# A change to a kernel

A Trainium2 kernel in Tile. Each change is traced through the code before it is run; then its result is given, and at the end why.

## The inputs

From the reference program:

~~~python
D_MODEL = 1024
BATCH = 1
SEQ = 512
DEPTH = 1
MIX_WIDTH = D_MODEL
MOBA_WIDTH = MIX_WIDTH // 2
MOBA_HEAD_DIM = 64
MOBA_HEADS = MOBA_WIDTH // MOBA_HEAD_DIM
MOBA_BLOCK = 256
MOBA_TOPK = 3
QUERY_CHUNK = 128
GDN_WIDTH = MIX_WIDTH - MOBA_WIDTH
GDN_HEAD_DIM = 128
GDN_HEADS = GDN_WIDTH // GDN_HEAD_DIM
GDN_CONV = 4
GDN_CHUNK = 64
IN_SPLITS = (MOBA_WIDTH,) * 4 + (GDN_WIDTH,) * 4 + (GDN_HEADS, GDN_HEADS)
IN_WIDTH = sum(IN_SPLITS)
RMS_EPS = 1e-6
NEG_INF = -1e30
CHUNK = 64
EPS = 1e-6
LRU_WIDTH = D_MODEL
LRU_HEADS = 8
LRU_HEAD_DIM = LRU_WIDTH // LRU_HEADS
LRU_CONV = 4
LRU_C = 8.0
CONV_WIDTH = D_MODEL
CONV_GROUPS = 8
CONV_K = 3
N_BRANCHES = 2
IN_COLS = 2 * LRU_WIDTH + 3 * CONV_WIDTH + N_BRANCHES * D_MODEL
PEER_HEADS = 8
PEER_NKEYS = 128
PEER_N = PEER_NKEYS * PEER_NKEYS
PEER_DKEY = 256
PEER_HALF = PEER_DKEY // 2
PEER_TOPK = 16
PEER_BLOCK = 128
_drawn_inputs = setup_inputs
def setup_inputs(seed=0):
    out = dict(first_inputs(seed))
    for name, value in second_inputs(seed + 1).items():
        if name != "x":
            out[name + "_2"] = value
    return out
def setup_inputs(seed=0):
    import zlib
    import numpy as np
    out = dict(_drawn_inputs(seed))
    spreads = {}
    factors = {'norm1_g_2': 2.831,
     'conv_a_b_2': 15.427,
     'b_a_2': 64.0,
     'b_x_2': 64.0,
     'norm2_g_2': 26.392,
     'final_g_2': 8.077}
    for name, (base, spread) in spreads.items():
        noise = np.random.default_rng([zlib.crc32(name.encode()), seed]).standard_normal(out[name].shape)
        drawn = base * np.exp(spread * noise) if base else spread * noise
        out[name] = __import__('jax').numpy.asarray(drawn.astype(out[name].dtype))
    for name, factor in factors.items():
        out[name] = (out[name] * factor).astype(out[name].dtype)
    return out
~~~

## The kernel

This version passes the check below. Parts that the changes do not touch are left out, as marked.

~~~python
from contextlib import ExitStack
import numpy as np
import concourse.bass as bass
import concourse.tile as tile
from concourse import mybir
F32 = mybir.dt.float32
F32R = mybir.dt.float32r
I32 = mybir.dt.int32
BF16 = mybir.dt.bfloat16
U32 = mybir.dt.uint32
AF = mybir.ActivationFunctionType
OP = mybir.AluOpType
AX = mybir.AxisListType
PSUM = bass.MemoryType.PSUM
T = 512
KD = 8
NEG = -1.0e30
DIST_MASK = 1.0e32
C_ID, C_U, C_M = 0, 128, 256
LEVELS = [1, 2, 4, 8, 16, 32, 64]
C_DIST = C_M + 128 * len(LEVELS)
C_IOTA = C_DIST + 512
C_W = C_IOTA + 128
def make_const():
# ... lines 25 to 28 left out
    for n, b in enumerate(LEVELS):
        blk = (p[:, None] // (2 * b)) == (p[None, :] // (2 * b))
# ... lines 31 to 37 left out
VEC = {}
# ... lines 39 to 41 left out
    VEC[_n] = (_off, _w)
    _off += _w
VEC_W = _off
# ... lines 45 to 85 left out
class K:
    pass
def first_loads(g, xr):
    nc = g.nc
    g.w0 = wblock_load(g, g.a["w1"][0])
    for k in range(KD):
        nc.sync.dma_start(xr[:, k, :], g.a["xT"][:, k, :])
    nc.sync.dma_start(g.cst, g.a["cst"])
def setup(g, tc, ctx, a):
    nc = tc.nc
    g.nc, g.tc, g.a = nc, tc, a
    g.const = ctx.enter_context(tc.tile_pool(name="const", bufs=1))
    g.wp = ctx.enter_context(tc.tile_pool(name="wp", bufs=WB))
    g.cst = g.const.tile([128, C_W], F32, name="cst")
    g.vec = g.const.tile([128, VEC_W], F32, name="vec")
    nc.sync.dma_start(g.vec, a["vec"])
    g.nhalf = g.const.tile([128, 64], F32, name="nhalf")
    nc.vector.memset(g.nhalf, -0.5)
    g.ones = g.const.tile([128, 1], F32, name="ones")
    nc.vector.memset(g.ones, 1.0)
    g.ident = g.cst[:, C_ID:C_ID + 128]
def vec(g, name, i, n=1):
    o, w = VEC[name]
    return g.vec[:, o + i:o + i + n]
def split(g, hi, lo, src, lo_eng=None):
    nc = g.nc
    nc.scalar.copy(hi, src)
    return (lo_eng or nc.vector).tensor_tensor(out=lo, in0=src, in1=hi.bitcast(F32), op=OP.subtract)
def wblock_load(g, src, k=KD, width=128):
    raw = g.wp.tile([128, k, width], F32, name="wraw", tag="wraw")
    g.nc.sync.dma_start(raw, src)
    return raw
def wblock(g, src, k=KD, width=128, lo_eng=None, ret=False, raw=None):
    nc = g.nc
    if raw is None:
        raw = wblock_load(g, src, k, width)
    hi = g.wp.tile([128, k, width], F32R, name="whi", tag="whi")
# ... lines 123 to 137 stand in the diff
    t = [pool.tile([128, n], F32, name=f"sp{i}") for i in range(4)]
    nc.scalar.activation(t[0], z, AF.Abs)
    nc.scalar.activation(t[1], t[0], AF.Exp, scale=-1.0)
    nc.vector.tensor_scalar(out=t[2], in0=t[1], scalar1=2.0, scalar2=None, op0=OP.add)
    nc.vector.reciprocal(t[2], t[2])
    nc.vector.tensor_tensor(out=t[1], in0=t[1], in1=t[2], op=OP.mult)
    nc.vector.tensor_tensor(out=t[2], in0=t[1], in1=t[1], op=OP.mult)
    nc.vector.tensor_scalar(out=t[3], in0=t[2], scalar1=1.0 / 17, scalar2=None, op0=OP.mult)
    for c in (15, 13, 11, 9, 7, 5, 3):
        nc.vector.scalar_tensor_tensor(t[3], t[3], 1.0 / c, t[2], op0=OP.add, op1=OP.mult)
    nc.vector.tensor_scalar(out=t[3], in0=t[3], scalar1=1.0, scalar2=None, op0=OP.add)
    nc.vector.scalar_tensor_tensor(t[3], t[3], 2.0, t[1], op0=OP.mult, op1=OP.mult)
    nc.vector.scalar_tensor_tensor(out, z, 0.0, t[3], op0=OP.max, op1=OP.add)
def scaled_split(g, hi, lo, x, name):
    nc = g.nc
    for k in range(KD):
        nc.scalar.activation(hi[:, k, :], x[:, k, :], AF.Copy, scale=vec(g, name, k))
        nc.vector.scalar_tensor_tensor(lo[:, k, :], x[:, k, :], vec(g, name, k), hi[:, k, :].bitcast(F32),
                                       op0=OP.mult, op1=OP.subtract)
def rms_sum(g, pool, src):
    nc = g.nc
    acc = pool.tile([128, T], F32, name="sacc", tag="cacc")
    for k in range(KD):
        if k == 0:
            nc.scalar.activation(acc, src(k), AF.Square)
        else:
            s = pool.tile([128, T], F32, name="ssq", tag="cth")
            nc.scalar.activation(s, src(k), AF.Square)
            nc.vector.tensor_tensor(out=acc, in0=acc, in1=s, op=OP.add)
    return acc
def rms_finish(g, pool, acc, rb, rtok, dim=1024, eps=1e-6):
    nc = g.nc
    st = g.pg.tile([128, 512], F32, name="st", tag="pg")
    for tt in range(4):
        nc.tensor.matmul(st[:, tt:tt + 1], acc[:, tt * 128:(tt + 1) * 128], g.ones, start=True, stop=True)
    ms = pool.tile([128, 4], F32, name="ms")
    nc.vector.tensor_scalar(out=ms, in0=st[:, :4], scalar1=1.0 / dim, scalar2=eps, op0=OP.mult, op1=OP.add)
    nc.gpsimd.tensor_tensor(out=rtok, in0=ms, in1=g.nhalf[:, :4], op=OP.pow)
    bc = g.pg.tile([128, 512], F32, name="bc", tag="pg")
    for tt in range(4):
        nc.tensor.transpose(bc[:, tt * 128:(tt + 1) * 128], rtok[:, tt:tt + 1].to_broadcast([128, 128]), g.ident)
# ... lines 179 to 219 stand in the diff
            return v
        def mm(o, l, r):
# ... lines 222 to 231 stand in the diff
            for t in (2, 1, 0):
# ... lines 233 to 280 stand in the diff
                for b in range(4):
                    mm(stp[:, qi * 4 + b:qi * 4 + b + 1], s2[:, b * 128:(b + 1) * 128], g.ones)
            rl2 = R.tile([128, 2, 4], F32, name="rl2")
            f2 = rl2.rearrange("p q b -> p (q b)")
            V.tensor_scalar(out=f2, in0=stp[:, :8], scalar1=1e-6, scalar2=None, op0=OP.add)
            nc.gpsimd.tensor_tensor(out=f2, in0=f2, in1=g.nhalf[:, :8], op=OP.pow)
            rk, rq = rl2[:, 0, :], rl2[:, 1, :]
            fv = R.tile([128, 4], F32, name="fv")
            fa = R.tile([128, 4], F32, name="fa")
            fk = R.tile([128, 4], F32, name="fk")
            fq = R.tile([128, 4], F32, name="fq")
            V.tensor_tensor(out=fv, in0=rk, in1=beta[:, :, h], op=OP.mult)
# ... lines 293 to 368 stand in the diff
                    V.tensor_copy(S2, pS[:, :128])
                else:
                    V.scalar_tensor_tensor(S2, S, el[:, b:b + 1], pS[:, :128], op0=OP.mult, op1=OP.add)
                S = S2
            so = R.tile([128, 4], F32, name="so")
            junk = R.tile([128, 128], F32, name="junk")
            for b in range(4):
                nc.scalar.activation(junk, po[:, b, :], AF.Square, scale=fq[:, b:b + 1], accum_out=so[:, b:b + 1])
            V.tensor_scalar(out=so, in0=so, scalar1=1.0 / 128, scalar2=1e-6, op0=OP.mult, op1=OP.add)
# ... lines 378 to 459 stand in the diff
    nc = g.nc
    V = nc.vector
    g.sp4 = g.const.tile([128, 8], F32, name="sp4")
    g.nsp4 = g.const.tile([128, 8], F32, name="nsp4")
    g.bh = g.const.tile([128, 16], F32, name="bh")
    with tc.tile_pool(name="lc", bufs=1) as P:
        o, w = VEC["lam"]
        nl = P.tile([128, 8], F32, name="nl")
        V.tensor_scalar(out=nl, in0=g.vec[:, o:o + 8], scalar1=-1.0, scalar2=None, op0=OP.mult)
        softplus(g, P, g.sp4, nl, 8)
    V.tensor_scalar(out=g.nsp4, in0=g.sp4, scalar1=-4.0, scalar2=None, op0=OP.mult)
    V.tensor_scalar(out=g.sp4, in0=g.sp4, scalar1=4.0, scalar2=None, op0=OP.mult)
    o, w = VEC["ba"]
    V.tensor_scalar(out=g.bh, in0=g.vec[:, o:o + 16], scalar1=0.5, scalar2=None, op0=OP.mult)
def block2(g, xr):
    nc, tc = g.nc, g.tc
    V = nc.vector
    with ExitStack() as ctx:
        P = ctx.enter_context(tc.tile_pool(name="b2", bufs=1, reuse_waits="tile"))
        R = ctx.enter_context(tc.tile_pool(name="b2r", bufs=2, reuse_waits="tile"))
        pb = g.pg
# ... lines 481 to 483 left out
        xhi = P.tile([128, 8, T], F32R, name="xhi")
        xlo = P.tile([128, 8, T], F32R, name="xlo")
        scaled_split(g, xhi, xlo, xr, "n1")
        rb = P.tile([128, T], F32, name="rb")
        rtok = P.tile([128, 4], F32, name="rtok")
        blk = [0]
        ahead = []
        def emit_tile():
            w = wblock(g, g.a["w2"][blk[0]])
            blk[0] += 1
            return proj_tile(g, w, xhi, xlo)
        def next_tile():
            return ahead.pop(0) if ahead else emit_tile()
        ssum = rms_sum(g, R, lambda k: xr[:, k, :])
        ahead += [emit_tile() for _ in range(2)]
        rms_finish(g, R, ssum, rb, rtok)
        mhi = P.tile([128, 8, T], F32R, name="mhi")
        mlo = P.tile([128, 8, T], F32R, name="mlo")
        def scaled(nm, out=None, half=False):
# ... lines 503 to 508 left out
        for i in range(8):
# ... lines 510 to 537 left out
            V.tensor_tensor_scan(hs, av, ti, 0.0, op0=OP.mult, op1=OP.add)
            ga = scaled("ga")
            g2 = t("g2")
            nc.scalar.activation(g2, ga, AF.Square)
            V.tensor_scalar(out=g2, in0=g2, scalar1=GC, scalar2=1.0, op0=OP.mult, op1=OP.add)
            nc.gpsimd.tensor_tensor(out=g2, in0=g2, in1=ga, op=OP.mult)
            nc.scalar.activation(g2, g2, AF.Tanh, scale=GS)
            V.scalar_tensor_tensor(g2, g2, 1.0, ga, op0=OP.add, op1=OP.mult)
# ... lines 546 to 550 left out
            nc.gpsimd.tensor_tensor(out=vb, in0=vb, in1=rb, op=OP.mult)
            V.tensor_tensor(out=cb[:, 2:2 + T], in0=next_tile(), in1=vb, op=OP.mult)
            bw = lambda k: vec(g, "cbw", i * 3 + k)
            yb = t("yb")
            nc.scalar.activation(yb, cb[:, 2:2 + T], AF.Copy, scale=bw(2))
            for k in (1, 0):
                V.scalar_tensor_tensor(yb, cb[:, k:k + T], bw(k), yb, op0=OP.mult, op1=OP.add)
            nc.gpsimd.tensor_tensor(out=yb, in0=yb, in1=bb, op=OP.mult)
            ma = scaled("ma", half=True)
            nc.scalar.activation(ma, ma, AF.Tanh)
            V.scalar_tensor_tensor(ma, ma, 1.0, hs, op0=OP.add, op1=OP.mult)
            mb = scaled("mb", half=True)
            nc.scalar.activation(mb, mb, AF.Tanh)
            V.scalar_tensor_tensor(mb, mb, 1.0, yb, op0=OP.add, op1=OP.mult)
            V.scalar_tensor_tensor(ma, ma, 0.5, mb, op0=OP.mult, op1=OP.add)
            nc.scalar.activation(mhi[:, i, :], ma, AF.Copy, scale=0.5)
            V.scalar_tensor_tensor(mlo[:, i, :], ma, 0.5, mhi[:, i, :].bitcast(F32), op0=OP.mult, op1=OP.subtract)
        for k in range(KD):
            ps = proj_tile(g, wblock(g, g.a["wo2"][k]), mhi, mlo)
            V.tensor_tensor(out=xr[:, k, :], in0=ps, in1=xr[:, k, :], op=OP.add)
GT = [0]
DT = [1, 2, 3]
ND = len(DT) * 128
TB = 32
NEXP = 128
START = [0]
for _a in range(8):
# ... lines 578 to 584 stand in the diff
    L = g.L
    pt = g.pg
    g.xtok = {tt: L.tile([128, 1024], F32, name=f"xtok{tt}") for tt in GT}
    g.xnt = {tt: L.tile([128, 1024], F32, name=f"xnt{tt}") for tt in GT}
    g.xhi = L.tile([128, 8, T], F32R, name="xhi")
    g.xlo = L.tile([128, 8, T], F32R, name="xlo")
    g.idxf = L.tile([128, 4, 128], F32, name="idxf")
    g.wgt = L.tile([128, 4, 128], F32, name="wgt")
    with ExitStack() as c2:
        P = c2.enter_context(tc.tile_pool(name="pq", bufs=1, reuse_waits="tile"))
        R = c2.enter_context(tc.tile_pool(name="pqr", bufs=2, reuse_waits="tile"))
        rank = P.tile([128, NCAND, 32], BF16, name="rank")
        nc.gpsimd.tensor_copy(rank, g.cst[:, C_IOTA:C_IOTA + NCAND, None].to_broadcast([128, NCAND, 32]))
        sk = P.tile([128, 16, 128], F32, name="sk")
        nc.sync.dma_start(sk, g.a["sk"])
        rb = P.tile([128, T], F32, name="rb")
        rtok = P.tile([128, 4], F32, name="rtok")
        rms_stats(g, R, lambda k: xr[:, k, :], rb, rtok)
        for k in range(KD):
            xn = R.tile([128, T], F32, name="xn")
            V.scalar_tensor_tensor(xn, xr[:, k, :], vec(g, "n2", k), rb, op0=OP.mult, op1=OP.mult)
            split(g, g.xhi[:, k, :], g.xlo[:, k, :], xn)
            for tt in GT:
                ps = pt.tile([128, 512], F32, name="tp", tag="pg")
                nc.tensor.transpose(ps[:, :128], xn[:, tt * 128:(tt + 1) * 128], g.ident)
                nc.scalar.copy(g.xnt[tt][:, k * 128:(k + 1) * 128], ps[:, :128])
        for h in range(8):
            val = R.tile([128, 4, 2, 16], F32, name="val")
            ind = R.tile([128, 4, 2, 16], U32, name="ind")
            for e in range(2):
                hp = 2 * h + e
                ps = proj_tile(g, wblock(g, g.a["wq"][hp]), g.xhi, g.xlo)
                qT = R.tile([128, T], F32, name="qT")
                nc.scalar.copy(qT, ps)
                ps = pt.tile([128, 512], F32, name="scp", tag="pg")
                for tt in range(4):
                    nc.tensor.matmul(ps[:, tt * 128:(tt + 1) * 128], qT[:, tt * 128:(tt + 1) * 128], sk[:, hp, :],
                                     start=True, stop=True)
                sc = R.tile([128, 4, 128], F32, name="sc")
                nc.scalar.copy(sc, ps.rearrange("p (a b) -> p a b", a=4))
# ... lines 625 to 665 left out
                ps = pt.tile([128, 512], F32, name="xp", tag="pg")
# ... lines 667 to 670 left out
    V = g.nc.vector
    n = x.shape[-1]
    y = pool.tile([128, 128], F32, name="t16")
    V.max(out=v[:, 0:8], in_=x)
    V.max_index(out=i[:, 0:8], in_max=v[:, 0:8], in_values=x)
    V.match_replace(out=y[:, :n], in_to_replace=v[:, 0:8], in_values=x, imm_value=-3.0e38)
    V.max(out=v[:, 8:16], in_=y[:, :n])
    V.max_index(out=i[:, 8:16], in_max=v[:, 8:16], in_values=y[:, :n])
def gate_matrix(g, gd):
    nc, tc = g.nc, g.tc
    V = nc.vector
    nb = 0
    with tc.tile_pool(name="peg", bufs=2, reuse_waits="tile") as R:
        iota = R.tile([128, 128, 4], BF16, name="iota", bufs=1)
        nc.gpsimd.tensor_copy(iota, g.cst[:, C_IOTA:C_IOTA + 128, None].to_broadcast([128, 128, 4]))
        for m, tt in enumerate(DT):
# ... lines 687 to 691 left out
            wT = R.tile([128, 128], F32, name="wT")
# ... lines 693 to 698 left out
            for b in range(128 // TB):
                stage = R.tile([128, 128, TB], F32, name="stage")
                for q in range(TB // 4):
# ... lines 702 to 706 left out
                    A = R.tile([128, 4, 128], F32, name="A")
# ... lines 708 to 717 left out
def peer_experts(g, out, xr, gd):
    nc, tc = g.nc, g.tc
    V = nc.vector
    NB = ND // TB
    with ExitStack() as ctx:
        P = ctx.enter_context(tc.tile_pool(name="pe", bufs=1, reuse_waits="tile"))
        R = ctx.enter_context(tc.tile_pool(name="per", bufs=2, reuse_waits="tile"))
        pu = g.ps2
        pa = ctx.enter_context(tc.tile_pool(name="pa", bufs=1, reuse_waits="tile", space=PSUM))
# ... lines 727 to 729 left out
        for tt in GT:
# ... lines 731 to 763 left out
        done = 0
        acc = [[pa.tile([128, 512], F32, name=f"acc{m}{e}") for e in range(2)] for m in range(len(DT))]
        c0 = DT[0] * 128
        for m, tt in enumerate(DT):
# ... lines 768 to 776 left out
        for n in range(NEXP + LAG):
            if n < NEXP:
                uh, ul, last = wblock(g, g.a["uT"][n], ret=True)
# ... lines 780 to 788 left out
            if i % 4 == 0:
                gt = R.tile([128, NB, 4, TB], F32, name="gate")
# ... lines 791 to 795 left out
            split(g, ch, cl, act)
# ... lines 797 to 800 left out
            x = split(g, vh, vl, vr, V if n < NEXP else nc.gpsimd)
            if n >= NEXP:
                last = x
            for m in range(len(DT)):
                ts = slice(m * 128, (m + 1) * 128)
                for l, r in ((ch, vh), (ch, vl), (cl, vh)):
                    for e in range(2):
                        es = slice(e * 512, (e + 1) * 512)
                        nc.tensor.matmul(acc[m][e], l[:, ts], r[:, es], start=False, stop=i == NEXP - 1 and l is cl)
            spent += 8 if n < NEXP else 4
            with tc.issue_after(last.ins):
                while done < min(len(steps), len(steps) * spent // (total - 40)):
                    f, s, i = steps[done]
                    f(s, i)
                    done += 1
        for m, tt in enumerate(DT):
            h = R.tile([128, 1024], F32, name="h", tag="row", bufs=3)
            for e in range(2):
                nc.scalar.copy(h[:, e * 512:(e + 1) * 512], acc[m][e])
            finish(h, tt)
def body(tc, a, out):
    nc = tc.nc
    g = K()
    with ExitStack() as ctx:
        setup(g, tc, ctx, a)
        g.xp = ctx.enter_context(tc.tile_pool(name="xp", bufs=1))
        xr = g.xp.tile([128, 8, T], F32, name="xr", tag="xr")
# ... lines 828 to 835 stand in the diff
            g.act = ctx.enter_context(tc.tile_pool(name="act", bufs=RUN, reuse_waits="tile"))
            peer_query(g, xr)
            gd = D.tile([ND // TB, 128, 128 * TB], F32, name="gd")
            gate_matrix(g, gd)
        peer_experts(g, out, xr, gd)
def kernel(**inputs):
    import concourse.bacc as bacc
    from concourse.bass_utils import run_bass_kernel_spmd
    nc = bacc.Bacc("TRN2", target_bir_lowering=False, num_devices=1)
    arrays = host(inputs)
    aps = {n: nc.dram_tensor(n, a.shape, mybir.dt.from_np(a.dtype), kind="ExternalInput").ap() for n, a in arrays.items()}
    out = nc.dram_tensor("out", (T, 1024), F32, kind="ExternalOutput").ap()
# ... lines 848 to 851 left out
~~~

## The check

Each version is built for the chip and then run in the instruction-level simulator with its race detector on. The run must end, and the outputs must be finite and agree with the reference within bounds. A version can fail by a data race, a semaphore race, a deadlock, NaN or inf, wrong values, a read of memory that it has not written, or a refusal by the build. The simulator fills memory that was never written with NaN and refuses most reads of bytes that still belong to an earlier tile. Tile gives a tile its slot at its first write; tiles of one tag take their slots in the order in which the code first writes them, while other ready work may be reordered; a deadlock over slots is found when the kernel is built. The race detector takes semaphore waits and drains, with what follows from them, as order. Queue order serves between TensorE's matmuls and transposes, except in the row-tile case below; on another engine it does not order a compute instruction's write after an earlier compute instruction's read, whatever the distance. It also counts as data races, when nothing orders them, two engines on one PSUM bank and 32-partition quadrant, reads included; two matmuls from different row tiles of one tiling mode into one bank and quadrant; and two Pool instructions in which different Q7 cores both read or both write the same 16 partitions, the cores being counted from each operand's start partition. A wait on an engine's compute instruction covers its earlier compute instructions. Most reads of SBUF or PSUM bytes last written under another tensor's name are refused, padding included.

## Change 1, to the kernel above

~~~diff
--- before.py
+++ after.py
@@ -123,15 +123,19 @@
     lo = g.wp.tile([128, k, width], F32R, name="wlo", tag="wlo")
     last = split(g, hi, lo, raw, lo_eng or nc.gpsimd)
     return (hi, lo, last) if ret else (hi, lo)
-def mm3(g, out, whi, wlo, xhi, xlo, ks):
+def mm3_steps(g, out, whi, wlo, xhi, xlo, ks):
     nc = g.nc
     ps = [(w, x, k) for w, x in ((whi, xhi), (wlo, xhi), (whi, xlo)) for k in ks]
     for j, (w, x, k) in enumerate(ps):
         nc.tensor.matmul(out, w(k), x(k), start=j == 0, stop=j == len(ps) - 1)
-def proj_tile(g, w, xhi, xlo):
+        yield
+def mm3(*args):
+    for _ in mm3_steps(*args):
+        pass
+def proj_tile(g, w, xhi, xlo, ks=range(KD)):
     ps = g.pmm.tile([128, 512], F32, name="mm", tag="mm")
     hi, lo = w
-    mm3(g, ps, lambda k: hi[:, k, :], lambda k: lo[:, k, :], lambda k: xhi[:, k, :], lambda k: xlo[:, k, :], range(KD))
+    mm3(g, ps, lambda k: hi[:, k, :], lambda k: lo[:, k, :], lambda k: xhi[:, k, :], lambda k: xlo[:, k, :], ks)
     return ps
 def softplus(g, pool, out, z, n):
     nc = g.nc
@@ -179,41 +183,25 @@
     nc.scalar.copy(rb, bc)
 def rms_stats(g, pool, src, rb, rtok):
     rms_finish(g, pool, rms_sum(g, pool, src), rb, rtok)
+FILL = 6
+LAGT = 30
+NCH = {"g": 2, "a": 1}
+CINB = 1
 def block1(g, xr):
     nc, tc = g.nc, g.tc
     V = nc.vector
     with ExitStack() as ctx:
         P = ctx.enter_context(tc.tile_pool(name="b1", bufs=1, reuse_waits="tile"))
         R = ctx.enter_context(tc.tile_pool(name="b1r", bufs=2, reuse_waits="tile"))
-        pg = g.pg
         xhi = P.tile([128, 8, T], F32R, name="xhi")
         xlo = P.tile([128, 8, T], F32R, name="xlo")
-        scaled_split(g, xhi, xlo, xr, "npre")
         rb = P.tile([128, T], F32, name="rb")
         rtok = P.tile([128, 4], F32, name="rtok")
-        blk = [0]
-        ahead = []
-        def emit_tile():
-            w = wblock(g, g.a["w1"][blk[0]], raw=None if blk[0] else g.w0)
-            blk[0] += 1
-            return proj_tile(g, w, xhi, xlo)
-        def next_tile():
-            return ahead.pop(0) if ahead else emit_tile()
-        ssum = rms_sum(g, R, lambda k: xr[:, k, :])
-        ahead += [emit_tile() for _ in range(2)]
-        rms_finish(g, R, ssum, rb, rtok)
-        gate = P.tile([128, 8], F32, name="gate")
-        nc.sync.dma_start(gate, g.a["gate"])
-        nea = P.tile([128, 4], F32, name="nea")
-        nc.scalar.activation(nea, gate[:, 0:4], AF.Exp)
-        V.tensor_scalar(out=nea, in0=nea, scalar1=-1.0, scalar2=None, op0=OP.mult)
-        o, w = VEC["convw"]
-        convw = P.tile([128, 48], F32, name="convwh")
-        V.tensor_scalar(out=convw, in0=g.vec[:, o:o + w], scalar1=0.5, scalar2=None, op0=OP.mult)
-        mixed = P.tile([128, 8, T], F32, name="mixed")
-        t4 = lambda nm, tag=None, bufs=1: R.tile([128, 4, 128], F32, name=nm, tag=tag or nm, bufs=bufs)
-        def four(fn):
-            ps = pg.tile([128, 512], F32, name="f4", tag="pg")
+        mixed = None
+        fl = lambda t: t.rearrange("p a b -> p (a b)")
+        t4 = lambda nm, tag=None, bufs=2: R.tile([128, 4, 128], F32, name=nm, tag=tag or nm, bufs=bufs)
+        def four(fn, tag="pg"):
+            ps = g.pg.tile([128, 512], F32, name="f4", tag=tag)
             v = ps.rearrange("p (b t) -> p b t", b=4)
             for b in range(4):
                 fn(v[:, b, :], b)
@@ -222,10 +210,18 @@
             nc.tensor.matmul(o, l, r, start=True, stop=True)
         mask = lambda n: g.cst[:, None, C_M + 128 * n:C_M + 128 * (n + 1)].to_broadcast([128, 4, 128])
         idb = g.ident[:, None, :].to_broadcast([128, 4, 128])
-        def conv_silu(ci, nm):
-            cin = R.tile([128, 3 + T], F32, name="cin", tag="cin")
+        res = {}
+        def tile_mm(i):
+            w = wblock(g, g.a["w1"][i], raw=None if i else g.w0)
+            ps = g.pmm.tile([128, 512], F32, name="mm", tag="mm")
+            yield from mm3_steps(g, ps, lambda k: w[0][:, k, :], lambda k: w[1][:, k, :], lambda k: xhi[:, k, :],
+                                 lambda k: xlo[:, k, :], range(KD))
+            res["ps"] = ps
+        def conv_silu(i, ci, nm, key):
+            yield from tile_mm(i)
+            cin = R.tile([128, 3 + T], F32, name="cin", tag="cin", bufs=CINB)
             nc.gpsimd.memset(cin[:, 0:3], 0.0)
-            V.tensor_tensor(out=cin[:, 3:3 + T], in0=next_tile(), in1=rb, op=OP.mult)
+            V.tensor_tensor(out=cin[:, 3:3 + T], in0=res["ps"], in1=rb, op=OP.mult)
             w = lambda t: convw[:, ci * 4 + t:ci * 4 + t + 1]
             acc = R.tile([128, T], F32, name="acc", tag="cacc")
             nc.scalar.activation(acc, cin[:, 3:3 + T], AF.Copy, scale=w(3))
@@ -233,48 +229,35 @@
                 V.scalar_tensor_tensor(acc, cin[:, t:t + T], w(t), acc, op0=OP.mult, op1=OP.add)
             th = R.tile([128, T], F32, name="th", tag="cth")
             nc.scalar.activation(th, acc, AF.Tanh)
-            dst = R.tile([128, 4, 128], F32, name=nm, tag=nm)
+            dst = t4(nm)
             V.scalar_tensor_tensor(dst.rearrange("p b t -> p (b t)"), th, 1.0, acc, op0=OP.add, op1=OP.mult)
-            return dst
-        heads = [[conv_silu(4, "dk"), conv_silu(0, "dq"), conv_silu(8, "dv")]]
-        wba = P.tile([128, 8, 8], F32, name="wba")
-        nc.sync.dma_start(wba, g.a["wba"])
-        wbh = P.tile([128, 8, 8], F32R, name="wbh")
-        wbl = P.tile([128, 8, 8], F32R, name="wbl")
-        split(g, wbh, wbl, wba)
-        beta = P.tile([128, 4, 4], F32, name="beta")
-        gl_ = P.tile([128, 4, 4], F32, name="gl_")
-        z = P.tile([128, 4, 4], F32, name="z")
-        ps = pg.tile([128, 512], F32, name="bap", tag="pg")
-        for tt in range(4):
-            ts = slice(tt * 128, (tt + 1) * 128)
-            mm3(g, ps[:, tt * 8:tt * 8 + 8], lambda k: xhi[:, k, ts], lambda k: xlo[:, k, ts], lambda k: wbh[:, k, :],
-                lambda k: wbl[:, k, :], range(KD))
-        ba = ps[:, :32].rearrange("p (a b) -> p a b", a=4)
-        rt3 = rtok[:, :, None].to_broadcast([128, 4, 4])
-        V.tensor_tensor(out=beta, in0=ba[:, :, 0:4], in1=rt3, op=OP.mult)
-        V.tensor_tensor(out=z, in0=ba[:, :, 4:8], in1=rt3, op=OP.mult)
-        V.tensor_tensor(out=z, in0=z, in1=gate[:, None, 4:8].to_broadcast([128, 4, 4]), op=OP.add)
-        fl = lambda t: t.rearrange("p a b -> p (a b)")
-        nc.scalar.activation(beta, beta, AF.Tanh, scale=0.5)
-        V.tensor_scalar(out=beta, in0=beta, scalar1=0.5, scalar2=0.5, op0=OP.mult, op1=OP.add)
-        softplus(g, P, fl(gl_), fl(z), 16)
-        V.tensor_tensor(out=gl_, in0=gl_, in1=nea[:, None, :].to_broadcast([128, 4, 4]), op=OP.mult)
-        ps = pg.tile([128, 512], F32, name="gcp", tag="pg")
-        nc.tensor.matmul(ps[:, :16], g.cst[:, C_U:C_U + 128], fl(gl_), start=True, stop=True)
-        nc.tensor.matmul(ps[:, 16:32], g.ones.to_broadcast([128, 128]), fl(gl_), start=True, stop=True)
-        gc = P.tile([128, 4, 4], F32, name="gc")
-        ngc = P.tile([128, 4, 4], F32, name="ngc")
-        egc = P.tile([128, 4, 4], F32, name="egc")
-        egl = P.tile([128, 4, 4], F32, name="egl")
-        V.tensor_copy(fl(gc), ps[:, :16])
-        V.tensor_scalar(out=fl(ngc), in0=ps[:, :16], scalar1=-1.0, scalar2=None, op0=OP.mult)
-        nc.scalar.activation(egc, gc, AF.Exp)
-        V.tensor_tensor(out=fl(egl), in0=ps[:, 16:32], in1=fl(gc), op=OP.subtract)
-        nc.scalar.activation(egl, egl, AF.Exp)
+            res[key] = dst
+        def attn_in(i, nm, scale, key):
+            yield from tile_mm(i)
+            t = R.tile([128, T], F32, name=nm)
+            V.scalar_tensor_tensor(t, res["ps"], scale, rb, op0=OP.mult, op1=OP.mult)
+            res[key] = t
+        def gate_in(i, k):
+            yield from tile_mm(i)
+            zh = R.tile([128, T], F32, name="zh", tag="cacc")
+            V.scalar_tensor_tensor(zh, res["ps"], 0.5, rb, op0=OP.mult, op1=OP.mult)
+            th = R.tile([128, T], F32, name="zt", tag="cth")
+            nc.scalar.activation(th, zh, AF.Tanh)
+            V.scalar_tensor_tensor(zg[:, k, :], th, 1.0, zh, op0=OP.add, op1=OP.mult)
+            res["z", k] = True
+        def filler():
+            for j in range(4):
+                yield from conv_silu(6 * j, 4 + j, "dk", ("dk", j))
+                yield from conv_silu(6 * j + 1, j, "dq", ("dq", j))
+                yield from conv_silu(6 * j + 2, 8 + j, "dv", ("dv", j))
+                yield from attn_in(6 * j + 3, "qT", 0.125, ("q", j))
+                yield from attn_in(6 * j + 4, "kT", 1.0, ("k", j))
+                yield from attn_in(6 * j + 5, "vT", 1.0, ("v", j))
+            for i, k in enumerate((4, 5, 6, 7, 0, 1, 2, 3)):
+                yield from gate_in(24 + i, k)
         def gdn(h):
-            dk, dq, dv = heads[0] if h == 0 else [conv_silu(c + h, nm) for c, nm in ((4, "dk"), (0, "dq"), (8, "dv"))]
-            stp = pg.tile([128, 512], F32, name="l2p", tag="pg")
+            dk, dq, dv = [res.pop((n, h)) for n in ("dk", "dq", "dv")]
+            stp = g.pg.tile([128, 512], F32, name="l2p", tag="pg")
             for qi, src in enumerate((dk, dq)):
                 s2 = R.tile([128, T], F32, name="s2", tag="cth")
                 nc.scalar.activation(s2, src.rearrange("p b t -> p (b t)"), AF.Square)
@@ -293,76 +276,85 @@
             V.tensor_tensor(out=fa, in0=fv, in1=rk, op=OP.mult)
             V.tensor_tensor(out=fk, in0=fa, in1=egc[:, :, h], op=OP.mult)
             V.tensor_scalar(out=fq, in0=rq, scalar1=128.0 ** -0.5, scalar2=None, op0=OP.mult)
+            yield
             gb = four(lambda o, b: nc.tensor.transpose(o, gc[:, b, h:h + 1].to_broadcast([128, 128]), g.ident))
-            E = t4("E")
+            E = t4("E", bufs=1)
             nc.scalar.activation(E, gb, AF.Exp)
             dec = t4("dec")
             for b in range(4):
                 nc.scalar.activation(dec[:, b, :], gb[:, b, :], AF.Abs, bias=ngc[:, b, h:h + 1])
             nc.scalar.activation(dec, dec, AF.Exp, scale=-1.0)
-            qd = t4("qd", bufs=2)
+            qd = t4("qd")
             nc.gpsimd.tensor_tensor(out=qd, in0=dq, in1=E, op=OP.mult)
             el = R.tile([128, 4], F32, name="el")
             nc.gpsimd.tensor_copy(el, E[:, :, 127])
+            yield
             ps = four(lambda o, b: mm(o, dk[:, b, :], dk[:, b, :]))
             A = t4("A")
             for b in range(4):
                 V.scalar_tensor_tensor(A[:, b, :], ps[:, b, :], fa[:, b:b + 1], dec[:, b, :], op0=OP.mult, op1=OP.mult)
+            A1 = t4("A1", "Ab")
+            nc.gpsimd.tensor_tensor(out=A1, in0=A, in1=mask(0), op=OP.mult)
+            D = t4("D")
+            nc.gpsimd.tensor_tensor(out=D, in0=idb, in1=A1, op=OP.subtract)
+            yield
             ps = four(lambda o, b: mm(o, dk[:, b, :], dq[:, b, :]))
-            it = t4("it", bufs=2)
+            it = t4("it")
             V.tensor_tensor(out=it, in0=ps, in1=dec, op=OP.mult)
             nc.gpsimd.tensor_tensor(out=it, in0=it, in1=g.cst[:, None, C_U:C_U + 128].to_broadcast([128, 4, 128]), op=OP.mult)
+            yield
             ps = four(lambda o, b: nc.tensor.transpose(o, dk[:, b, :], g.ident))
             kb = t4("kb")
-            kd = t4("kd", bufs=2)
+            kd = t4("kd")
             V.tensor_tensor(out=kb, in0=ps, in1=fk[:, :, None].to_broadcast([128, 4, 128]), op=OP.mult)
             for b in range(4):
                 nc.scalar.activation(kd[:, b, :], ps[:, b, :], AF.Copy, scale=egl[:, b, h:h + 1])
+            yield
             ps = four(lambda o, b: nc.tensor.transpose(o, dv[:, b, :], g.ident))
             vb = t4("vb")
             for b in range(4):
                 nc.scalar.activation(vb[:, b, :], ps[:, b, :], AF.Copy, scale=fv[:, b:b + 1])
-            A1 = t4("A1", "Ab", 2)
-            nc.gpsimd.tensor_tensor(out=A1, in0=A, in1=mask(0), op=OP.mult)
-            D = t4("D", bufs=2)
-            nc.gpsimd.tensor_tensor(out=D, in0=idb, in1=A1, op=OP.subtract)
+            yield
             ps = four(lambda o, b: nc.tensor.transpose(o, A1[:, b, :], g.ident))
-            X = t4("X", bufs=2)
+            X = t4("X")
             V.tensor_tensor(out=X, in0=idb, in1=ps, op=OP.subtract)
             for n in range(1, len(LEVELS)):
-                Ab = t4("Abn", "Ab", 2)
+                Ab = t4("Abn", "Ab")
                 nc.gpsimd.tensor_tensor(out=Ab, in0=A, in1=mask(n), op=OP.mult)
+                yield
                 ps = four(lambda o, b: mm(o, Ab[:, b, :], X[:, b, :]))
                 p1 = t4("p1")
                 nc.scalar.copy(p1, ps)
+                yield
                 ps = four(lambda o, b: mm(o, D[:, b, :], p1[:, b, :]))
-                X2 = t4("X2", "X", 2)
-                V.tensor_tensor(out=X2, in0=X, in1=ps, op=OP.subtract)
+                V.tensor_tensor(out=X, in0=X, in1=ps, op=OP.subtract)
                 if n < len(LEVELS) - 1:
-                    ps = four(lambda o, b: nc.tensor.transpose(o, X2[:, b, :], g.ident))
-                    D = t4("D2", "D", 2)
+                    yield
+                    ps = four(lambda o, b: nc.tensor.transpose(o, X[:, b, :], g.ident))
                     nc.scalar.copy(D, ps)
-                X = X2
+            yield
             ps = four(lambda o, b: mm(o, X[:, b, :], vb[:, b, :]))
-            u = t4("u", bufs=2)
+            u = t4("u", "A")
             nc.scalar.copy(u, ps)
             ps = four(lambda o, b: mm(o, kb[:, b, :], X[:, b, :]))
-            wT = t4("wT", bufs=2)
+            wT = t4("wT", "Ab")
             nc.scalar.copy(wT, ps)
             po = g.ps2.tile([128, 512], F32, name="po", tag="pu").rearrange("p (b t) -> p b t", b=4)
             S = None
             for b in range(4):
                 vn = u[:, b, :]
+                yield
                 if S is not None:
-                    pw = pg.tile([128, 512], F32, name="pw", tag="pg")
+                    pw = g.pg.tile([128, 512], F32, name="pw", tag="pg")
                     mm(pw[:, :128], wT[:, b, :], S)
                     vn = R.tile([128, 128], F32, name="vn")
                     V.tensor_tensor(out=vn, in0=u[:, b, :], in1=pw[:, :128], op=OP.subtract)
                     nc.tensor.matmul(po[:, b, :], qd[:, b, :], S, start=True, stop=False)
+                    yield
                 nc.tensor.matmul(po[:, b, :], it[:, b, :], vn, start=S is None, stop=True)
                 if b == 3:
                     break
-                pS = pg.tile([128, 512], F32, name="pS", tag="pg")
+                pS = g.pg.tile([128, 512], F32, name="pS", tag="pg")
                 mm(pS[:, :128], kd[:, b, :], vn)
                 S2 = R.tile([128, 128], F32, name="S2", tag="S")
                 if S is None:
@@ -378,82 +370,175 @@
             ro = R.tile([128, 4], F32, name="ro")
             nc.gpsimd.tensor_tensor(out=ro, in0=so, in1=g.nhalf[:, :4], op=OP.pow)
             V.tensor_tensor(out=ro, in0=ro, in1=fq, op=OP.mult)
-            on = t4("on")
+            on = t4("on", bufs=1)
             V.tensor_tensor(out=on, in0=po, in1=ro[:, :, None].to_broadcast([128, 4, 128]), op=OP.mult)
+            yield
+            yield
+            yield
             ps = four(lambda o, b: nc.tensor.transpose(o, on[:, b, :], g.ident))
             nc.scalar.activation(mixed[:, 4 + h, :].rearrange("p (b t) -> p b t", b=4), ps, AF.Copy, scale=vec(g, "gnw", 0))
         def attn(j):
-            qT = R.tile([128, T], F32, name="qT")
-            V.scalar_tensor_tensor(qT, next_tile(), 0.125, rb, op0=OP.mult, op1=OP.mult)
-            kT = R.tile([128, T], F32, name="kT")
-            V.tensor_tensor(out=kT, in0=next_tile(), in1=rb, op=OP.mult)
-            vT = R.tile([128, T], F32, name="vT", bufs=1)
-            V.tensor_tensor(out=vT, in0=next_tile(), in1=rb, op=OP.mult)
-            ps = four(lambda o, b: nc.tensor.transpose(o, vT[:, b * 128:(b + 1) * 128], g.ident))
-            vt = t4("vt", bufs=2)
+            qT, kT, vT = [res.pop((n, j)) for n in ("q", "k", "v")]
+            ps = four(lambda o, b: nc.tensor.transpose(o, vT[:, b * 128:(b + 1) * 128], g.ident), "pt")
+            vt = t4("vt", bufs=1)
             nc.scalar.copy(vt, ps)
+            yield
             po = g.ps2.tile([128, 512], F32, name="pa", tag="pu").rearrange("p (b e d) -> p b e d", b=4, e=2)
             lsum = R.tile([128, 4, 2], F32, name="lsum")
-            for qt in range(4):
-                ql = slice(qt * 128, (qt + 1) * 128)
+            items = [(qt, e) for qt in range(4) for e in range(2)]
+            soft = {}
+            def scores(qt, e):
                 n = (qt + 1) * 128
-                for e in range(2):
-                    hp = slice(e * 64, e * 64 + 64)
-                    sc = pg.tile([128, 512], F32, name="s_", tag="pg")
-                    mm(sc[:, :n], qT[hp, ql], kT[hp, :n])
-                    lg = R.tile([128, 512], F32, name="lg")
-                    dist = g.cst[:, C_DIST + 384 - qt * 128:C_DIST + 512]
-                    V.scalar_tensor_tensor(lg[:, :n], dist, -(2.0 ** -(2 * j + e + 1)), sc[:, :n], op0=OP.mult, op1=OP.add)
-                    nmx = R.tile([128, 1], F32, name="nmx")
-                    V.tensor_reduce(out=nmx, in_=lg[:, :n], axis=AX.X, op=OP.max, negate=True)
-                    nc.scalar.activation(lg[:, :n], lg[:, :n], AF.Exp, bias=nmx, accum_out=lsum[:, qt, e:e + 1])
-                    pt = pg.tile([128, 512], F32, name="pt", tag="pg")
-                    for k in range(qt + 1):
-                        nc.tensor.transpose(pt[:, k * 128:(k + 1) * 128], lg[:, k * 128:(k + 1) * 128], g.ident)
-                    pts = R.tile([128, 512], F32, name="pts")
-                    nc.scalar.copy(pts[:, :n], pt[:, :n])
-                    for k in range(qt + 1):
-                        nc.tensor.matmul(po[:, qt, e, :], pts[:, k * 128:(k + 1) * 128], vt[:, k, hp], start=k == 0, stop=k == qt)
+                hp = slice(e * 64, e * 64 + 64)
+                sc = g.pg.tile([128, 512], F32, name="s_", tag="pt")
+                mm(sc[:, :n], qT[hp, qt * 128:(qt + 1) * 128], kT[hp, :n])
+                lg = R.tile([128, 512], F32, name="lg", bufs=3)
+                dist = g.cst[:, C_DIST + 384 - qt * 128:C_DIST + 512]
+                V.scalar_tensor_tensor(lg[:, :n], dist, -(2.0 ** -(2 * j + e + 1)), sc[:, :n], op0=OP.mult, op1=OP.add)
+                nmx = R.tile([128, 1], F32, name="nmx")
+                V.tensor_reduce(out=nmx, in_=lg[:, :n], axis=AX.X, op=OP.max, negate=True)
+                nc.scalar.activation(lg[:, :n], lg[:, :n], AF.Exp, bias=nmx, accum_out=lsum[:, qt, e:e + 1])
+                return lg
+            def transposes(qt, lg):
+                n = (qt + 1) * 128
+                pt = g.pg.tile([128, 512], F32, name="pt", tag="pt")
+                for k in range(qt + 1):
+                    nc.tensor.transpose(pt[:, k * 128:(k + 1) * 128], lg[:, k * 128:(k + 1) * 128], g.ident)
+                pts = R.tile([128, 512], F32, name="pts", tag="p1")
+                nc.scalar.copy(pts[:, :n], pt[:, :n])
+                return pts
+            def values(qt, e, pts):
+                for k in range(qt + 1):
+                    nc.tensor.matmul(po[:, qt, e, :], pts[:, k * 128:(k + 1) * 128], vt[:, k, e * 64:e * 64 + 64],
+                                     start=k == 0, stop=k == qt)
+            pts = {}
+            for i in range(len(items) + 4):
+                if 0 <= i - 4 < len(items):
+                    values(*items[i - 4], pts.pop(i - 4))
+                if i < len(items):
+                    soft[i] = scores(*items[i])
+                yield
+                if 0 <= i - 2 < len(items):
+                    pts[i - 2] = transposes(items[i - 2][0], soft.pop(i - 2))
+                yield
             rl = R.tile([128, 4, 2], F32, name="rl")
             V.reciprocal(rl, lsum)
-            oa = t4("oa", "on")
+            oa = t4("oa", "on", 1)
             V.tensor_tensor(out=oa.rearrange("p b (e d) -> p b e d", e=2), in0=po,
                             in1=rl[:, :, :, None].to_broadcast([128, 4, 2, 64]), op=OP.mult)
-            ps = four(lambda o, b: nc.tensor.transpose(o, oa[:, b, :], g.ident))
+            yield
+            yield
+            ps = four(lambda o, b: nc.tensor.transpose(o, oa[:, b, :], g.ident), "pt")
             nc.scalar.copy(mixed[:, j, :].rearrange("p (b t) -> p b t", b=4), ps)
-        for h in range(4):
-            gdn(h)
-            attn(h)
-        mhi = P.tile([128, 8, T], F32R, name="mhi", tag="xhi")
-        mlo = P.tile([128, 8, T], F32R, name="mlo", tag="xlo")
-        zt = []
-        for k in (4, 5, 6, 7, 0, 1, 2, 3):
-            zh = R.tile([128, T], F32, name="zh", tag="cacc")
-            V.scalar_tensor_tensor(zh, next_tile(), 0.5, rb, op0=OP.mult, op1=OP.mult)
-            th = R.tile([128, T], F32, name="zt", tag="cth")
-            nc.scalar.activation(th, zh, AF.Tanh)
-            V.scalar_tensor_tensor(zh, th, 1.0, zh, op0=OP.add, op1=OP.mult)
-            nc.gpsimd.tensor_tensor(out=mixed[:, k, :], in0=mixed[:, k, :], in1=zh, op=OP.mult)
-        for k in range(KD):
-            split(g, mhi[:, k, :], mlo[:, k, :], mixed[:, k, :])
-        mo = P.tile([128, 8, T], F32, name="mo", tag="mixed")
-        for k in range(KD):
-            ps = proj_tile(g, wblock(g, g.a["wo1"][k]), mhi, mlo)
-            nc.scalar.activation(mo[:, k, :], ps, AF.Copy, scale=vec(g, "npost", k))
-            s2 = R.tile([128, T], F32, name="mosq", tag="cth")
-            nc.scalar.activation(s2, ps, AF.Square)
-            if k == 0:
-                osum = R.tile([128, T], F32, name="osum", tag="cacc")
-                V.tensor_copy(osum, s2)
-            else:
-                V.tensor_tensor(out=osum, in0=osum, in1=s2, op=OP.add)
-        rb2 = P.tile([128, T], F32, name="rb2", tag="rb")
-        rt2 = P.tile([128, 4], F32, name="rt2", tag="rtok")
-        rms_finish(g, R, osum, rb2, rt2)
+        scaled_split(g, xhi, xlo, xr, "npre")
+        gate = P.tile([128, 8], F32, name="gate")
+        nc.sync.dma_start(gate, g.a["gate"])
+        nea = P.tile([128, 4], F32, name="nea")
+        nc.scalar.activation(nea, gate[:, 0:4], AF.Exp)
+        V.tensor_scalar(out=nea, in0=nea, scalar1=-1.0, scalar2=None, op0=OP.mult)
+        o, w = VEC["convw"]
+        convw = P.tile([128, 48], F32, name="convwh")
+        V.tensor_scalar(out=convw, in0=g.vec[:, o:o + w], scalar1=0.5, scalar2=None, op0=OP.mult)
+        wba = P.tile([128, 8, 8], F32, name="wba")
+        nc.sync.dma_start(wba, g.a["wba"])
+        wbh = P.tile([128, 8, 8], F32R, name="wbh")
+        wbl = P.tile([128, 8, 8], F32R, name="wbl")
+        split(g, wbh, wbl, wba)
+        ssum = rms_sum(g, R, lambda k: xr[:, k, :])
+        fill = filler()
+        state = {"n": 0, "live": True}
+        def pump(n):
+            for _ in range(n):
+                if not state["live"]:
+                    return
+                try:
+                    next(fill)
+                    state["n"] += 1
+                except StopIteration:
+                    state["live"] = False
+        with tc.manual_schedule(engines={mybir.EngineType.PE}) if MANUAL else ExitStack():
+            pump(44)
+            rms_finish(g, R, ssum, rb, rtok)
+            beta = P.tile([128, 4, 4], F32, name="beta")
+            gl_ = P.tile([128, 4, 4], F32, name="gl_")
+            z = P.tile([128, 4, 4], F32, name="z")
+            ps = g.pg.tile([128, 512], F32, name="bap", tag="pg")
+            for tt in range(4):
+                ts = slice(tt * 128, (tt + 1) * 128)
+                mm3(g, ps[:, tt * 8:tt * 8 + 8], lambda k: xhi[:, k, ts], lambda k: xlo[:, k, ts], lambda k: wbh[:, k, :],
+                    lambda k: wbl[:, k, :], range(KD))
+            ba = ps[:, :32].rearrange("p (a b) -> p a b", a=4)
+            rt3 = rtok[:, :, None].to_broadcast([128, 4, 4])
+            V.tensor_tensor(out=beta, in0=ba[:, :, 0:4], in1=rt3, op=OP.mult)
+            V.tensor_tensor(out=z, in0=ba[:, :, 4:8], in1=rt3, op=OP.mult)
+            V.tensor_tensor(out=z, in0=z, in1=gate[:, None, 4:8].to_broadcast([128, 4, 4]), op=OP.add)
+            nc.scalar.activation(beta, beta, AF.Tanh, scale=0.5)
+            V.tensor_scalar(out=beta, in0=beta, scalar1=0.5, scalar2=0.5, op0=OP.mult, op1=OP.add)
+            softplus(g, P, fl(gl_), fl(z), 16)
+            V.tensor_tensor(out=gl_, in0=gl_, in1=nea[:, None, :].to_broadcast([128, 4, 4]), op=OP.mult)
+            pump(48)
+            ps = g.pg.tile([128, 512], F32, name="gcp", tag="pg")
+            nc.tensor.matmul(ps[:, :16], g.cst[:, C_U:C_U + 128], fl(gl_), start=True, stop=True)
+            nc.tensor.matmul(ps[:, 16:32], g.ones.to_broadcast([128, 128]), fl(gl_), start=True, stop=True)
+            gc = P.tile([128, 4, 4], F32, name="gc")
+            ngc = P.tile([128, 4, 4], F32, name="ngc")
+            egc = P.tile([128, 4, 4], F32, name="egc")
+            egl = P.tile([128, 4, 4], F32, name="egl")
+            V.tensor_copy(fl(gc), ps[:, :16])
+            V.tensor_scalar(out=fl(ngc), in0=ps[:, :16], scalar1=-1.0, scalar2=None, op0=OP.mult)
+            nc.scalar.activation(egc, gc, AF.Exp)
+            V.tensor_tensor(out=fl(egl), in0=ps[:, 16:32], in1=fl(gc), op=OP.subtract)
+            nc.scalar.activation(egl, egl, AF.Exp)
+            mixed = g.xp.tile([128, 8, T], F32, name="mixed", tag="xr")
+            zg = P.tile([128, 8, T], F32, name="zg")
+            ready = {}
+            todo = {"g": list(range(4)), "a": list(range(4))}
+            run = []
+            while todo["g"] or todo["a"] or run or state["live"]:
+                for kind, last, mk in (("g", "dv", gdn), ("a", "v", attn)):
+                    if todo[kind] and sum(1 for c in run if c[0] == kind) < NCH[kind]:
+                        h = todo[kind][0]
+                        if (last, h) in res:
+                            r = ready.setdefault((kind, h), state["n"])
+                            if state["n"] - r >= LAGT or not state["live"]:
+                                todo[kind].pop(0)
+                                run.append((kind, mk(h)))
+                for c in list(run):
+                    try:
+                        next(c[1])
+                    except StopIteration:
+                        run.remove(c)
+                    pump(FILL if len(run) < 3 else FILL // 2)
+                if not run:
+                    pump(FILL)
+            mhi = P.tile([128, 8, T], F32R, name="mhi", tag="xhi")
+            mlo = P.tile([128, 8, T], F32R, name="mlo", tag="xlo")
+            for k in (4, 5, 6, 7, 0, 1, 2, 3):
+                V.tensor_tensor(out=mixed[:, k, :], in0=mixed[:, k, :], in1=zg[:, k, :], op=OP.mult)
+                split(g, mhi[:, k, :], mlo[:, k, :], mixed[:, k, :])
+            xk = [R.tile([128, T], F32, name=f"xk{k}", tag=("dk", "dq", "dv", "cin")[k % 4]) for k in range(KD)]
+            for k in range(KD):
+                nc.sync.dma_start(xk[k], g.a["xT"][:, k, :])
+            mo = g.xp.tile([128, 8, T], F32, name="mo", tag="xr")
+            for k in range(KD):
+                ps = proj_tile(g, wblock(g, g.a["wo1"][k]), mhi, mlo, (4, 5, 6, 7, 0, 1, 2, 3))
+                nc.scalar.activation(mo[:, k, :], ps, AF.Copy, scale=vec(g, "npost", k))
+                s2 = R.tile([128, T], F32, name="mosq", tag="cth")
+                nc.scalar.activation(s2, ps, AF.Square)
+                if k == 0:
+                    osum = R.tile([128, T], F32, name="osum", tag="cacc")
+                    V.tensor_copy(osum, s2)
+                else:
+                    V.tensor_tensor(out=osum, in0=osum, in1=s2, op=OP.add)
+            rb2 = P.tile([128, T], F32, name="rb2", tag="rb")
+            rt2 = P.tile([128, 4], F32, name="rt2", tag="rtok")
+            rms_finish(g, R, osum, rb2, rt2)
         for k in range(KD):
             e = nc.gpsimd if k in (2, 5, 7) else V
             e.tensor_tensor(out=mo[:, k, :], in0=mo[:, k, :], in1=rb2, op=OP.mult)
-            e.tensor_tensor(out=xr[:, k, :], in0=mo[:, k, :], in1=xr[:, k, :], op=OP.add)
+            e.tensor_tensor(out=mo[:, k, :], in0=mo[:, k, :], in1=xk[k], op=OP.add)
+        return mo
+MANUAL = True
 GC = 0.044715
 GS = float(np.sqrt(2.0 / np.pi))
 def lru_constants(g, tc):
@@ -578,7 +663,7 @@
     START.append(START[-1] + 16 // (_a + 1))
 NCAND = START[-1] + 8
 RUN = 32
-PM = 3
+PM = 2
 def peer_query(g, xr):
     nc, tc = g.nc, g.tc
     V = nc.vector
@@ -828,8 +913,8 @@
         first_loads(g, xr)
         g.ps2 = ctx.enter_context(tc.tile_pool(name="ps2", bufs=2, space=PSUM))
         D = ctx.enter_context(tc.tile_pool(name="ped", bufs=1, space=bass.MemoryType.DRAM))
-        with tc.tile_pool(name="pmm", bufs=PM, space=PSUM) as g.pmm, tc.tile_pool(name="pg", bufs=6 - PM, space=PSUM) as g.pg:
-            block1(g, xr)
+        with tc.tile_pool(name="pmm", bufs=PM, space=PSUM) as g.pmm, tc.tile_pool(name="pg", bufs=2, space=PSUM) as g.pg:
+            xr = block1(g, xr)
             lru_constants(g, tc)
             block2(g, xr)
             g.L = ctx.enter_context(tc.tile_pool(name="L", bufs=1, reuse_waits="tile"))
~~~

### Trace

1. Hunks in order.
 - `mm3` becomes a generator `mm3_steps` that yields after each matmul; `proj_tile` gains `ks`.
 - `block1` is rewritten as generators. The fillers `conv_silu`, `attn_in` and `gate_in` use `g.pmm` tag "mm" and SBUF tags cin, cacc, cth, dk, dq, dv, qT, kT, vT.
 - `gdn` and `attn` yield. Tags A, Ab, D, X and p1 are shared by two heads or by attention, and PSUM gets a second tag "pt".
 - A driver runs two `gdn` and one `attn` with `pump`, under `manual_schedule` for the PE.
 - `mixed` and `mo` take tag "xr" in `g.xp`; x is read again into `xk`; `block1` returns `mo`.
 - `PM` goes from 3 to 2 and `pg` gets bufs=2.

2. PSUM total. `pmm` has tag "mm" × 2, `pg` has "pg" × 2 and "pt" × 2, and `ps2` has "pu" × 2. That is 2 + 4 + 2 = 8 banks, which is all the Trainium skill gives. It fits exactly.

3. `xr` and its slot. `xp` has bufs=1, so `mixed` gets the slot once the first x has no readers left. Those readers are `scaled_split` and `rms_sum`, both before the driver. `mo` follows after the splits read `mixed`. Every `mixed[:, k, :]` is written for k 0 to 3 by `attn` and 4 to 7 by `gdn`, and `zg` by the eight `gate_in`. No read comes before its write.

4. `xk` tags: k=3 and k=7 both take "cin", declared with `bufs=CINB` (1) in `conv_silu` and with the default in `xk`. If there is one slot, `xk[7]` waits for the last add on `xk[3]`. Its DMA is on SP, which is not in the manual set, so the `wo1` loads may go ahead of it. How the builder treats the two counts is not shown, so nothing is rested on it.

5. Filler arithmetic. One tile is 3 × 8 = 24 yields, so tile i has its 24 matmuls in filler steps 24i+1 to 24i+24, and its VectorE evacuation is emitted in step 24(i+1)+1. Hence dv0 is done at step 73, v0 at 145, dv1 at 217, v1 at 289, dv2 at 361, dv3 at 505. For head 3, q is tile 21 (steps 505–528), k is tile 22 (529–552), v is tile 23 (from 553).

6. Lengths. `gdn` has 6 yields, then 17 in the level loop, 1, then 7 in the chain and 3 more: 34, ending on its 35th `next`. `attn` has 1 + 24 + 2 = 27, ending on its 28th. `scores(*items[i])` stands in `next` number 2 + 2i, so the last, i=7, is in `next` 16.

7. Driver by hand.
 - n = 44 + 48 = 92 at entry. `LAGT` 30 is met at 122, so g0 starts in round 1 with 6 steps a round.
 - a0 is ready at 146 and starts in round 10, n=176, 12 a round.
 - g1 is ready at 224 and starts in round 17, n=260; three chains give 9 a round.
 - g0 ends in round 35, n=440; a0 ends in round 37, n=464.
 - `ready.setdefault` is reached only when a place is free, so g2 counts from 440 and starts in round 39 (n=470), while a1 counts from 464 and starts in round 41 (n=494), order g1, g2, a1.

8. Can three accumulators want the two "pu" slots? `gdn` holds `po` over nexts 26–32 and `attn` over 10–26. g0's runs over rounds 26–32 against a0's 19–35; g1's over 42–48, before a1's first write in round 50; g2's over 64–70 against a1's 50–66; g3's over 80–86 against a2's from 78. Never more than two at once.

9. Shared SBUF tags in the pair of `gdn`s. `u` (tag A) and `wT` (tag Ab) of g1 come in round 41, when g2 writes its `A` and `A1`; g1's own A and last Ab have had their readers by then, so two slots serve. Two `pts` can be live in tag p1 while a `gdn` writes `p1`; for the order g1, g2, a1 the waiting copy is freed by PE work of the next round, and one "pg" bank stays available for it.

10. Do qT and kT have enough slots? `t = R.tile([128, T], F32, name=nm)` in a pool with bufs=2 gives two per name. q2 (evacuated at step 385) takes q0's slot: a0's `next` 16 is in round 25, n about 332, so earlier in PE order. That one closes.

11. q3 is the fourth qT tile. The slots hold q1 and q2; q2's head has not started, so q1's slot must come free, and q1 is last read by a1's `scores` for i=7, in `next` 16, round 56. The evacuation of q3 is emitted in step 529. From n=494 at 9 a round, round 46 ends at 548, so step 529 falls in round 44 and a1 has done at most three or four nexts. The evacuation must therefore wait for later PE work. kT is the same: k3, emitted in step 553, needs k1's slot, also freed only by a1's `next` 16.

12. Does the PE reach that work? Tile 21 holds one "mm" bank until `V.scalar_tensor_tensor(t, res["ps"], scale, rb, ...)` reads it, and that instruction waits for q1. Tile 22 holds the other bank and its evacuation waits for k1. Tile 23's first matmul, step 553, needs a third bank and `PM = 2`. In round 47 (n 548 to 557), after g1 and g2 are stepped and before a1's seventh `next`, step 553 is issued. At that place a1 has issued scores only for items 0, 1 and 2. Scores 3 to 7 come later on the PE.

13. Could reordering escape it? VectorE may run other ready work, but that does not release q1. The PE is under `tc.manual_schedule(engines={mybir.EngineType.PE}) if MANUAL` with `MANUAL = True`; its name and use of step-by-step emission indicate that the PE keeps the written order. Then step 553 waits on q3's or k3's evacuation, which waits on q1/k1, which waits on a1's scores standing behind step 553 on the same queue. The cycle is closed. Were the PE free to reorder, a1's scores could go first and it would dissolve.

14. Remaining places: `rb2` takes tag "rb" after its last readers in the fillers, which run out before the driver ends. The operands of the `mm3` matmuls are F32R pairs as before, GpSimd is given only SBUF operands, and `mixed` times `zg` is all in SBUF. Nothing there is met before the slot cycle.

15. Weighing: the cycle over qT/kT and the two "mm" banks in head 3 follows from fixed counts on any schedule that keeps PE order. It would be found while slots are assigned in the build, ahead of any numeric or race fault. What remains doubtful is only the exact meaning of the manual schedule. The forecast is a deadlock.

Verdict before the run: it deadlocks (chance of passing: 17 in 100).

### Result

The version was refused by the build.

~~~text
AssertionError: In a pool, same tags must have the same bufs, align_bytes and offset, but bufs 2 != 1 or align_bytes 32 != 32 or offset None != None for cin
  line 934, in kernel: body(tc, aps, out)
  line 917, in body: xr = block1(g, xr)
  line 519, in block1: xk = [R.tile([128, T], F32, name=f"xk{k}", tag=("dk", "dq", "dv", "cin")[k % 4]) for k in range(KD)]
~~~

## Trying a fix

The message compares bufs for tag `cin`: the default 2 in the `xk` line against `CINB = 1` in `conv_silu`. Step 4 saw both counts but left them open. Change 1 set it off at k=3. Tag "qT" has two slots and T floats, so it holds both tiles without more SBUF; no other printed tag mixes counts. Two later faults stand behind it. `pump(44)` passes step 25, whose evacuation reads `rb` before `rms_finish` writes it; only 24 steps may precede that write. Steps 11 to 13 also hold: step 553 waits for q3's evacuation, hence for q1, read by scores behind it. Stopping the filler at 24 * 22 = 528 steps until two heads have emitted all their scores restores that order without extra slots.

~~~diff
--- before.py
+++ after.py
@@ -418,4 +418,5 @@
                 if i < len(items):
                     soft[i] = scores(*items[i])
+                    state["scored"] += i == len(items) - 1
                 yield
                 if 0 <= i - 2 < len(items):
@@ -447,8 +448,8 @@
         ssum = rms_sum(g, R, lambda k: xr[:, k, :])
         fill = filler()
-        state = {"n": 0, "live": True}
+        state = {"n": 0, "live": True, "scored": 0}
         def pump(n):
             for _ in range(n):
-                if not state["live"]:
+                if not state["live"] or (state["n"] == 24 * 22 and state["scored"] < 2):
                     return
                 try:
@@ -458,6 +459,7 @@
                     state["live"] = False
         with tc.manual_schedule(engines={mybir.EngineType.PE}) if MANUAL else ExitStack():
-            pump(44)
+            pump(24)
             rms_finish(g, R, ssum, rb, rtok)
+            pump(20)
             beta = P.tile([128, 4, 4], F32, name="beta")
             gl_ = P.tile([128, 4, 4], F32, name="gl_")
@@ -517,5 +519,5 @@
                 V.tensor_tensor(out=mixed[:, k, :], in0=mixed[:, k, :], in1=zg[:, k, :], op=OP.mult)
                 split(g, mhi[:, k, :], mlo[:, k, :], mixed[:, k, :])
-            xk = [R.tile([128, T], F32, name=f"xk{k}", tag=("dk", "dq", "dv", "cin")[k % 4]) for k in range(KD)]
+            xk = [R.tile([128, T], F32, name=f"xk{k}", tag=("dk", "dq", "dv", "qT")[k % 4]) for k in range(KD)]
             for k in range(KD):
                 nc.sync.dma_start(xk[k], g.a["xT"][:, k, :])
~~~

All `xk` tags now have two slots, `rb` is written before its first reader, and q3 and k3 are evacuated after a1's last scores. a1 starts at n=494, so the stop at 528 is lifted in round 56; g3 then starts in round 59, and three accumulators never overlap. The SBUF total grows by nothing, but it was never reached and rests on left-out counts such as `WB`. That, and an unseen slot cycle, are the main risks. Chance of passing: 66 in 100.

The patched version passed the check.

The run confirms that "qT" gives `xk` one slot count and that the whole patch passes; the patched version was not run on a chip. The tag change cures the refusal. The moved `pump` calls and the stop at step 528 were not tested alone, so the run does not prove either of them needed. The stop holds the filler back: once step 528 is emitted, in round 44, no further step is emitted until a1's last scores in round 56. No other printed tag needs mending.

## Why change 1 failed

In one pool, all tiles of a tag share one set of slots, so the builder demands one bufs, one align_bytes and one offset for the tag, with the pool's default counted where a call passes none. The rule is in the message itself. Before the change there was no `xk`, and the only cin tile took the default of the pool `R`.

For `rb` the rule is that code may read a tile only after code that writes it. Before the change, `next_tile()` was evacuated after `rms_finish`, and the code of the two tiles emitted ahead of it does not read `rb`.

On a chip. The build refuses this version, so no program exists and nothing reaches a chip.

The trace in hindsight. Step 4 stood at the place and saw both counts, then wrote "How the builder treats the two counts is not shown, so nothing is rested on it." Elsewhere the code repeats a non-default count when it shares a tag: `on = t4("on", bufs=1)` and `oa = t4("oa", "on", 1)`.

Steps 11 to 13 built the qT/kT slot cycle, and step 15 ranked it first. Its forecast of a deadlock was wrong for this run: the assertion stops tracing earlier, so that cycle was not run. The patched version removes the ordering it rests on, so its pass does not show whether the cycle would have been met.

Step 7 counted the 44 steps of `pump(44)`, and step 14 looked at the last readers of `rb`, but no step looked at what those 44 steps read. Step 5's own formula puts the first evacuation, a reader of `rb`, at step 25, ahead of the write of `rb` in `rms_finish`. That read of unwritten memory was not run either.

To carry over. When a change puts new tiles on an existing tag, compare the effective bufs, align_bytes and offset of every tile call with that tag in that pool, pool default included. When emission moves into generators, count the steps that run before an operand is written, and see that none of them reads it, as with `rb` here.
